# A change to a kernel

A Trainium2 kernel in raw Bass. Each change is traced through the code before it is run; then its result is given, and at the end why.

## The inputs

From the reference program:

~~~python
D_MODEL = 1024
BATCH = 1
SEQ = 1024
DEPTH = 1
DEC_BATCH = 8
DEC_SEQ = 1
PAST_LEN = 4096
PAGE_SIZE = 128
SWA_CONFIGS = ((128, 1), (512, 4), (2048, 16))
N_SWA_GROUPS = 3
SWA_HEADS = 8
SWA_HEAD_DIM = 64
SWA_WIDTH = N_SWA_GROUPS * SWA_HEADS * SWA_HEAD_DIM
SWA_OUT = SWA_HEADS * SWA_HEAD_DIM
SWA_BLOCK = 128
DN_HEADS = 8
DN_DK = 128
DN_DV = 128
DN_CONV = 4
DN_CONV_DIM = DN_HEADS * (2 * DN_DK + DN_DV)
DN_CHUNK = 64
N_EXPERT_GROUPS = 4
EXPERTS_PER_GROUP = 8
N_EXPERTS = N_EXPERT_GROUPS * EXPERTS_PER_GROUP
TOP_K_IN_GROUP = 2
D_EXPERT = 512
MOE_BLOCK = 128
EPS = 1e-6
IN_SIZES = (SWA_WIDTH, SWA_WIDTH, SWA_WIDTH, DN_CONV_DIM, DN_HEADS, DN_HEADS, DN_HEADS * DN_DV, D_MODEL, D_MODEL)
IN_WIDTH = 3 * SWA_WIDTH + DN_CONV_DIM + 2 * DN_HEADS + DN_HEADS * DN_DV + 2 * D_MODEL
kernel_name = "dilated_swa_gdn_hmoe_step"
~~~

The reference program's inputs, by name, type and shape:

~~~text
x_prompt: float32 [1, 1024, 1024]
x_sample: float32 [8, 1, 1024]
cache_swa0_kv: float32 [1, 8, 128, 2, 8, 64]
cache_swa1_kv: float32 [1, 8, 512, 2, 8, 64]
cache_swa2_kv: float32 [1, 8, 2048, 2, 8, 64]
state_dn_conv: float32 [1, 8, 3, 3072]
state_dn_S: float32 [1, 8, 8, 128, 128]
ln1_g: float32 [1, 1024]
w_in: float32 [1, 1024, 10768]
q_norm_g: float32 [1, 3, 64]
k_norm_g: float32 [1, 3, 64]
dn_conv_w: float32 [1, 4, 3072]
dn_a_log: float32 [1, 8]
dn_dt_bias: float32 [1, 8]
dn_norm_g: float32 [1, 128]
w_out_a: float32 [1, 512, 1024]
w_out_b: float32 [1, 1024, 1024]
w_o: float32 [1, 1024, 1024]
ln2_g: float32 [1, 1024]
w_rg: float32 [1, 1024, 4]
b_rg: float32 [1, 4]
w_re: float32 [1, 1024, 32]
b_re: float32 [1, 32]
w_e_gate: float32 [1, 32, 1024, 512]
w_e_up: float32 [1, 32, 1024, 512]
w_e_down: float32 [1, 32, 512, 1024]
~~~

## The kernel

This version passes the check below. Parts that the changes do not touch are left out, as marked.

~~~python
from contextlib import ExitStack
import concourse.bass as bass
from concourse import mybir
F32 = mybir.dt.float32
BF16 = mybir.dt.bfloat16
I32 = mybir.dt.int32
U32 = mybir.dt.uint32
ALU = mybir.AluOpType
ACT = mybir.ActivationFunctionType
AX = mybir.AxisListType
P = 128
D = 1024
KD = D // P
SEQ = 1024
NB = 8
TOK = SEQ + NB
NT = SEQ // P
# ... lines 18 to 30 left out
NE, NGE, EPG = 32, 4, 8
# ... lines 32 to 46 left out
def bcast(ap, shape):
    return ap.to_broadcast(shape)
# ... lines 49 to 77 left out
    before = [j for j in range(n) if SLOTS[j] == SLOTS[n]]
# ... lines 79 to 87 left out
    elif kind in ("ga", "gb"):
# ... lines 89 to 106 left out
    step = Chain(pool, m.pool_step)
# ... lines 108 to 110 left out
    step(nc.gpsimd.affine_select(out=m.ident, in_=m.ident, compare_op=ALU.not_equal, fill=1.0, base=0,
                                 pattern=[[-1, P]], channel_multiplier=1))
# ... lines 113 to 115 left out
    step = Chain(dve, m.parity_ready)
# ... lines 117 to 125 left out
    step = Chain(pool, m.mask_step)
    step(nc.gpsimd.memset(m.mask_band, 0.0))
    yield
    step(nc.gpsimd.affine_select(out=m.triu, in_=m.ones, compare_op=ALU.is_ge, fill=0.0, base=0,
                                 pattern=[[1, P]], channel_multiplier=-1))
    yield
    step(nc.gpsimd.affine_select(out=m.mask_band[:, 0:P], in_=m.mask_band[:, 0:P],
                                 compare_op=ALU.is_ge, fill=NEG, base=0,
                                 pattern=[[1, P]], channel_multiplier=-1))
    yield
    step(nc.gpsimd.affine_select(out=m.mask_band[:, P:2 * P], in_=m.mask_band[:, P:2 * P],
                                 compare_op=ALU.is_ge, fill=NEG, base=0,
                                 pattern=[[-1, P]], channel_multiplier=1))
# ... lines 139 to 144 left out
    step(nc.gpsimd.affine_select(out=m.scratch_mask[:, 0:P], in_=m.scratch_mask[:, 0:P],
                                 compare_op=ALU.is_ge, fill=NEG, base=0,
                                 pattern=[[1, P]], channel_multiplier=-1))
# ... lines 148 to 234 left out
def stage_attention(nc, m):
# ... lines 236 to 244 left out
    with ExitStack() as ctx:
        def sb(name, shape, dt=F32):
            return ctx.enter_context(nc.sbuf_tensor("at_" + name, shape, dt))[:]
# ... lines 248 to 273 left out
        S = semaphores(nc, m, "at", "q_projected k_projected v_projected q_squared k_squared q_summed k_summed "
                       "q_rstd k_rstd q_scaled k_scaled q_normed k_normed v_copied q_turned k_turned qT_ready "
                       "kT_ready scores_ready masked max_ready probs_ready probs_turned pT_ready heads_done o_ready "
                       "q_mean k_mean gain_landed")
# ... lines 278 to 299 left out
        with nc.Block() as block:
# ... lines 301 to 368 left out
            def _(pe):
# ... lines 370 to 435 left out
                def scores(a, hp):
                    g, t = prompt[a]
                    first = P * (not has_prev(g, t))
                    if 4 * a + hp >= 2:
                        pe.wait_ge(S["masked"], 4 * a + hp - 1)
                    for blk in range(first // P, 2):
                        for h in range(2):
                            own = slice(64 * h, 64 * h + 64)
# ... lines 444 to 473 left out
                def turn_k(n):
                    a = number[jobs[n]]
                    pe.wait_ge(S["k_normed"], n + 1)
                    if a >= 1:
                        pe.wait_ge(S["masked"], 4 * a)
# ... lines 479 to 524 left out
            def _(dve):
                def mask_and_max(a, hp):
# ... lines 527 to 532 left out
                    first = P * (not has_prev(g, t))
                    mask = m.mask_pair if g == 2 else m.mask_band[:, first:2 * P]
                    nc.vector.tensor_tensor(prob[:, hp % 2, :, first:2 * P], sps[:, hp % 2, :, first:2 * P],
                                            bcast(mask.unsqueeze(1), [P, 2, 2 * P - first]), ALU.add
                                            ).then_inc(S["masked"], 1)
                    dve.wait_ge(S["masked"], 4 * a + hp + 1)
                    nc.vector.tensor_reduce(orow[:, a % 2, HW + 2 * hp:HW + 2 * hp + 2], prob[:, hp % 2, :, first:2 * P],
                                            AX.X, ALU.max, negate=True).then_inc(S["max_ready"], 1)
                def copy_pT(a, hp):
                    g, t = prompt[a]
                    first = P * (not has_prev(g, t))
# ... lines 544 to 589 left out
                def sample_cols(g):
                    dve.wait_ge(R["exp_done"], g + 1)
                    for w, col in enumerate((d_top[:, 0:1], d_top[:, 1:2], d_prob[:, P:P + 1])):
                        ins = nc.vector.tensor_scalar(d_cols[:, w, :], of_h, col, None, ALU.mult)
                    ins.then_inc(R["cols_ready"], 1)
# ... lines 595 to 625 left out
                def square_sum(n, which):
# ... lines 627 to 630 left out
                    nc.vector.tensor_reduce(stat[banded(t, w), w, 0, :],
                                            sq[banded(t, w), w, :].rearrange("p (h e) -> p h e", h=NH),
                                            AX.X, ALU.add).then_inc(S[which + "_summed"], 1)
# ... lines 634 to 678 left out
            def _(act):
# ... lines 680 to 694 left out
                def exps(a, hp):
                    g, t = prompt[a]
                    first = P * (not has_prev(g, t))
# ... lines 698 to 705 left out
                for att, nxt in steps:
# ... lines 707 to 727 left out
                    if att:
                        act.wait_ge(S["heads_done"], 4 * a + 4)
                        nc.scalar.activation(orow[:, a % 2, 0:HW], po[:, :], ACT.Copy).then_inc(S["o_ready"], 1)
            @block.gpsimd
            def _(pool):
                for n, (g, t) in enumerate(jobs):
                    r = rows(t)
                    for which in "kq":
                        w = "qk".index(which)
                        own = stat[banded(t, w), w]
# ... lines 738 to 756 left out
def stage_deltanet(nc, m):
    G3, C3 = 3, TOK // 3
    NC = NT
    with ExitStack() as ctx:
        def sb(name, shape, dt=F32):
            return ctx.enter_context(nc.sbuf_tensor("dn_" + name, shape, dt))[:]
        work, at = m.ring[:, 0:3, :].rearrange("p a b -> p (a b)"), [0]
# ... lines 764 to 766 left out
        cm = carve(2 * 4 * TOK).rearrange("p (a w t) -> p a w t", a=2, w=4)
        raw = carve(TOK + 3)
# ... lines 769 to 784 stand in the diff
        qs = sb("qs", [P, P])
        st_o = sb("st_o", [P, 3, NC])
        gate = sb("gate", [P, 6, NT + 1, DNH])
        beta, egc, neg_egc, kd, gcp, neg_gc, egt = (sb(x, [P, NC, DNH]) for x in
                                                    ("beta", "egc", "neg_egc", "kd", "gcp", "neg_gc", "egt"))
        bankp = [ctx.enter_context(nc.psum_tensor(f"dn_p{i}", [P, 512], F32))[:] for i in range(3)]
        x = [ctx.enter_context(nc.psum_tensor(f"dn_x{i}", [P, 4, P], F32))[:] for i in range(5)]
        baT = sqs[:, 0:2 * P + NB]
# ... lines 793 to 806 stand in the diff
        S_stored = [semaphore(nc, m, f"dn_S_stored{i}") for i in range(2)]
        for h in range(DNH):
# ... lines 809 to 812 left out
        def half(t, u):
            return t[:, 4 * u:4 * u + 4]
        def items_upto(slot):
            return -(-ITEMS * (slot + 1) // 24)
        with nc.Block() as block:
            @block.sync
            def _(sp):
# ... lines 820 to 824 left out
                for h in range(DNH):
# ... lines 826 to 833 left out
                    if h >= 1:
                        sp.wait_ge(S["S_ready"], NC * h)
                        sp.dma_start(m.p_S[h - 1], S_[:, (h - 1) % 2, :]).then_inc(S_stored[(h - 1) % 2], 16)
                sp.wait_ge(S["S_ready"], NC * DNH)
# ... lines 838 to 841 left out
            def _(pe):
# ... lines 843 to 869 left out
                def own(t, c):
# ... lines 871 to 896 left out
                def key_products(h, u):
                    k = cm[:, h % 2, 1]
                    pe.wait_ge(S["silu_done"], 3 * h + 1)
                    if u:
                        pe.wait_ge(S["U_ready"], 2 * h + 1)
                    elif h:
                        pe.wait_ge(S["Tt_updated"], 12 * h)
                        pe.wait_ge(S["M_copied"], 12 * h)
                    else:
                        pe.wait_ge(S["gates_ready"], 1)
                    for c in range(4):
                        mm = nc.tensor.matmul(x[2][:, c, :], own(k, 4 * u + c), own(k, 4 * u + c), start=True, stop=True)
# ... lines 909 to 917 left out
                        mm.then_inc(S["R_done"], 1)
                        yield
# ... lines 920 to 926 stand in the diff
                    weights = chunk(pe, m, "dn", h).rearrange("p (k w n) -> p k w n", k=KD, w=4)
                    for part in ("k", "q"):
# ... lines 929 to 946 left out
                def turn_keys_values(h, i):
                    src, u = cm[:, h % 2, 1 if i < 2 else 2], i % 2
                    if i >= 2:
                        pe.wait_ge(S["silu_done"], 3 * h + 3)
                        pe.wait_ge(S["aT_ready"], 2 * h + u + 1)
                    elif h:
                        pe.wait_ge(S["S_ready"], NC * h)
                    for c in range(4):
                        mm = nc.tensor.transpose(side_bank[u][:, c, :], own(src, 4 * u + c), m.ident)
                    mm.then_inc(S["kv_turned"], 1)
                def query_products(h, u):
                    q, k = (cm[:, h % 2, w] for w in range(2))
                    pe.wait_ge(S["kv_ready"], 4 * h + u + 1)
                    for c in range(4):
                        mm = nc.tensor.matmul(side_bank[u][:, c, :], own(k, 4 * u + c), own(q, 4 * u + c),
                                              start=True, stop=True)
                    mm.then_inc(S["QK_done"], 1)
                def turn_o(h, u):
# ... lines 965 to 967 left out
                    for c in range(4):
# ... lines 969 to 1001 stand in the diff
                        elif lev < 3:
                            query_products(h, lev - 1)
                        elif lev == 3:
                            turn_keys_values(h, 2)
                            turn_keys_values(h, 3)
# ... lines 1007 to 1012 stand in the diff
                    state = S_[:, h % 2, :]
                    if point == 0:
                        if c:
                            pe.wait_ge(S["S_ready"], n)
                        else:
# ... lines 1018 to 1021 left out
                            pe.wait_ge(S["aT_ready"], 2 * (h + 1))
                        nc.tensor.matmul(ks_ps, k, state, start=True, stop=True).then_inc(S["ks_done"], 1)
                        if n:
                            pe.wait_ge(S["o_added"], n)
                        if c == 0:
                            pe.wait_ge(S["Tt_updated"], 12 * (h + 1))
# ... lines 1028 to 1034 stand in the diff
                        pe.wait_ge(S["qs_scaled"], n + 1)
                        nc.tensor.matmul(o2_ps, aT[:, c, :], vn, start=True, stop=True).then_inc(S["o2_done"], 1)
                for h in range(-1, DNH):
# ... lines 1038 to 1040 left out
                    for c in range(NC):
# ... lines 1042 to 1054 left out
            def _(act):
# ... lines 1056 to 1068 left out
                def evacuate(h, part, j):
# ... lines 1070 to 1072 left out
                    if part == "z":
                        ins = nc.scalar.activation(cm[:, h % 2, 3, j * C3:(j + 1) * C3], bank, ACT.Silu)
                    else:
# ... lines 1076 to 1080 left out
                        ins = nc.scalar.activation(raw[:, 3 + j * C3:3 + (j + 1) * C3], bank, ACT.Copy)
                    ins.then_inc(S["evac_act"], 1)
# ... lines 1083 to 1086 left out
                def square(h, part):
# ... lines 1088 to 1091 left out
                    elif h:
                        act.wait_ge(S["TMt_done"], 12 * h)
                    nc.scalar.activation(sqs, cm[:, h % 2, WPOS[part], :], ACT.Square).then_inc(S["squared"], 1)
                def exponentiate(h, u):
                    act.wait_ge(S["gates_ready"], 1)
                    act.wait_ge(S["R_done"], 2 * h + u + 1)
                    if h:
                        act.wait_ge(S["aT_ready"], 2 * h)
                    for c in range(4 * u, 4 * u + 4):
                        nc.scalar.activation(decay[:, c, :], x[u][:, c % 4, :], ACT.Exp,
# ... lines 1102 to 1109 stand in the diff
                            act.wait_ge(S["M_done"], 12 * h + 2 * lev + u + 1)
                            if lev:
# ... lines 1112 to 1124 stand in the diff
                def recur(h, c, point):
                    n = NC * h + c
                    if point == 0:
                        act.wait_ge(S["qs_done"], n + 1)
                        if n:
                            act.wait_ge(S["o_added"], n)
                        nc.scalar.activation(qs, qs_ps, ACT.Copy, scale=egc[:, c, h:h + 1]
                                             ).then_inc(S["qs_scaled"], 1)
                    elif point == 1:
                        act.wait_ge(S["v_done"], n + 1)
                        if n:
                            act.wait_ge(S["o2_done"], n)
                        nc.scalar.activation(vn, v_ps, ACT.Copy, scale=weight[:, h % 2, c:c + 1]
                                             ).then_inc(S["vn_copied"], 1)
                def beside(h, slot):
                    if slot in (2, 4, 6):
                        evacuate(h, "k", slot // 2 - 1)
                    elif slot == 10:
# ... lines 1143 to 1180 left out
            def _(dve):
# ... lines 1182 to 1210 left out
                for a, n in ((0, 16), (1, 8)):
                    c = slice(16 * a, 16 * a + n)
# ... lines 1213 to 1221 left out
                step(nc.vector.tensor_tensor(kd, gt, gcp, ALU.subtract))
                nc.vector.tensor_copy(beta, m.beta_all[:, 0:NT]).then_inc(S["gates_stepped"], 1)
                dve.wait_ge(S["act_gates"], 8)
# ... lines 1225 to 1230 stand in the diff
                    n = 3 * h + i
                    if tap == 1:
# ... lines 1233 to 1235 left out
                    ins = nc.vector.scalar_tensor_tensor(out=conv[:, 0:SEQ], in0=raw[:, tap:tap + SEQ],
                                                         scalar=m.conv_w[:, cw, tap:tap + 1], in1=conv[:, 0:SEQ],
                                                         op0=ALU.mult, op1=ALU.add)
                    if tap < 3:
                        ins.then_inc(S["tapped"], 1)
# ... lines 1241 to 1243 left out
                    for j in range(3):
                        ins = nc.vector.scalar_tensor_tensor(out=new, in0=m.conv_state[:, cw, :, j],
                                                             scalar=m.conv_w[:, cw, j:j + 1], in1=new,
                                                             op0=ALU.mult, op1=ALU.add)
                        if j < 2:
                            step(ins)
                    ins.then_inc(S["conv_done"], 1)
                def keep_sums(h, w):
                    dve.wait_ge(S["ssq_done"], 2 * h + w + 1)
                    nc.vector.tensor_scalar(m.norm_s[:, w, h:h + 1], bankp[0][0:NB, NT:NT + 1], EPS, None, ALU.add)
                    if w:
                        nc.vector.tensor_scalar(nq[:, h % 2], bankp[0][:, 0:NT], EPS, EPS * DK, ALU.add, ALU.mult
# ... lines 1256 to 1259 left out
                    nc.vector.tensor_scalar(nk, bankp[0][:, 0:NT], EPS, None, ALU.add).then_inc(S["ssq_kept"], 1)
                    dve.wait_ge(S["ssq_kept"], 2 * h + 1)
                    step(nc.vector.reciprocal(inv_nk, nk))
                    nc.vector.tensor_tensor(weight[:, h % 2], beta[:, :, h], inv_nk, ALU.mult
                                            ).then_inc(S["weight_ready"], 1)
# ... lines 1265 to 1271 stand in the diff
                        ins = nc.vector.scalar_tensor_tensor(out=U_[:, c, :], in0=x[2][:, c - 4 * u, :],
                                                             scalar=weight[:, h % 2, c:c + 1], in1=decay[:, c, :],
# ... lines 1274 to 1283 stand in the diff
                            20: ("v", 1), 21: ("v", 2), 22: ("v", 3)}
                    if slot == 12:
                        keep_sums(h, 0)
                    elif slot == 19:
                        keep_sums(h, 1)
                    elif slot in taps:
# ... lines 1290 to 1292 left out
                    elif slot in (15, 18):
                        first_Tt(h, slot // 18)
                def keep_keys_values(h, i):
                    u = i % 2
                    dve.wait_ge(S["kv_turned"], 4 * h + i + 1)
                    if i < 2:
                        ins = nc.vector.tensor_tensor(half(Kdec, u), side_bank[u],
                                                      half(bcast(kd[:, :, h:h + 1], [P, NC, P]), u), ALU.mult)
                    else:
                        dve.wait_ge(S["root_ready"], h + 1)
                        ins = nc.vector.tensor_tensor(half(Vt, u), side_bank[u],
                                                      half(bcast(root_nk.unsqueeze(2), [P, NC, P]), u), ALU.mult)
                    ins.then_inc(S["kv_ready"], 1)
                def keep_queries(h, u):
                    dve.wait_ge(S["QK_done"], 2 * h + u + 1)
                    nc.vector.tensor_tensor(half(aT, u), side_bank[u], half(decay, u), ALU.mult
                                            ).then_inc(S["aT_ready"], 1)
# ... lines 1310 to 1315 left out
                def sum_o(h):
                    dve.wait_ge(S["o_squared"], h + 1)
                    nc.vector.tensor_reduce(st_o[:, 0, :], o_sq, AX.X, ALU.add).then_inc(S["o_summed"], 1)
                def scale_o(h):
                    dve.wait_ge(S["o_rstd"], h + 1)
                    nc.vector.tensor_tensor(o_all, o_all, bcast(st_o[:, 2, :].unsqueeze(2), [P, NC, P]), ALU.mult
                                            ).then_inc(S["o_scaled"], 1)
                def levels(h):
# ... lines 1324 to 1331 stand in the diff
                            if h:
                                sum_o(h - 1)
                        elif lev < 3:
                            keep_queries(h, lev - 1)
                            if lev == 2 and h:
                                scale_o(h - 1)
                        elif lev == 3:
                            keep_keys_values(h, 2)
                            keep_keys_values(h, 3)
                        elif lev == 4 and h:
# ... lines 1342 to 1344 left out
                def recur(h, c, point):
                    n = NC * h + c
                    state = S_[:, h % 2, :]
                    if point == 0:
                        dve.wait_ge(S["ks_done"], n + 1)
                        nc.vector.scalar_tensor_tensor(out=X, in0=ks_ps, scalar=neg_egc[:, c, h:h + 1],
                                                       in1=Vt[:, c, :], op0=ALU.mult, op1=ALU.add
                                                       ).then_inc(S["X_ready"], 1)
                    elif point == 2:
# ... lines 1354 to 1357 left out
                        dve.wait_ge(S["o2_done"], n + 1)
                        dve.wait_ge(S["qs_scaled"], n + 1)
# ... lines 1360 to 1381 left out
            def _(pool):
# ... lines 1383 to 1395 left out
                def root(h):
                    pool.wait_ge(S["ssq_kept"], 2 * h + 1)
# ... lines 1398 to 1419 stand in the diff
                    step(nc.gpsimd.tensor_tensor(st_o[:, 1, :], st_o[:, 1, :], nq[:, h % 2], ALU.add))
                    nc.gpsimd.tensor_tensor(st_o[:, 2, :], st_o[:, 1, :], m.minus_half[:, 0:NC], ALU.pow
                                            ).then_inc(S["o_rstd"], 1)
                for h in range(-1, DNH):
                    if h + 1 < DNH:
                        g = h + 1
# ... lines 1426 to 1445 stand in the diff
def stage_decode_deltanet(nc, m):
    HB = DNH * NB
    with ExitStack() as ctx:
        def sb(name, shape, dt=F32):
            return ctx.enter_context(nc.sbuf_tensor("dd_" + name, shape, dt))[:]
        def ps(name, shape):
            return ctx.enter_context(nc.psum_tensor("dd_" + name, shape, F32))[:]
        state = [m.ring[:, j, :].rearrange("p (b h v) -> p b h v", b=4, h=DNH) for j in SLOTS_S]
# ... lines 1454 to 1465 left out
        S = semaphores(nc, m, "dd", "diag_ready gates_spread eg_ready step qk_spread multiplied vnew_ready v_spread "
                       "outer_ready S_ready squares_summed mean_ready rstd_ready tails_turned tails_copied")
# ... lines 1468 to 1584 left out
def stage_mix(nc, m):
    with ExitStack() as ctx:
        def sb(name, shape, dt=F32):
            return ctx.enter_context(nc.sbuf_tensor("mx_" + name, shape, dt))[:]
# ... lines 1589 to 1596 left out
        ya_ps = ctx.enter_context(nc.psum_tensor("mx_ya", [P, 512], F32))[:]
        oA_ps = ctx.enter_context(nc.psum_tensor("mx_oA", [P, 4, P], F32))[:]
        S = semaphores(nc, m, "mx", "ln_done lse_ready exp_done merge_step oA_ready oA_turned oAT_ready "
                       "product_done gate_ready ya_done part_done gated mix_ready zeros_ready y_cleared")
# ... lines 1601 to 1619 left out
        with nc.Block() as block:
# ... lines 1621 to 1700 left out
            def _(act):
# ... lines 1702 to 1707 left out
                def keep_oA(t):
# ... lines 1709 to 1713 left out
                    nc.scalar.activation(oAT[:, j % 2, :, at:at + r], oA_ps[:, :, 0:r], ACT.Copy).then_inc(S["oAT_ready"], 1)
# ... lines 1715 to 1732 left out
            def _(dve):
# ... lines 1734 to 1762 left out
                def mix(n):
# ... lines 1764 to 1772 left out
                    for dst, a, b in outs:
                        ins = nc.vector.tensor_tensor(dst, ya_ps[:, a:b], gates[:, 1, a:b], ALU.mult)
# ... lines 1775 to 1777 left out
                    for dst, a, b in outs:
                        ins = nc.vector.tensor_tensor(dst, dst, part[:, n % 2, a:b], ALU.add)
# ... lines 1780 to 1791 left out
def stage_residual(nc, m):
    with ExitStack() as ctx:
        def sb(name, shape, dt=F32):
            return ctx.enter_context(nc.sbuf_tensor("rs_" + name, shape, dt))[:]
# ... lines 1796 to 1802 left out
        S = semaphores(nc, m, "rs", "x1_done x1_ready squared mean_ready rstd_ready h_ready h_turned hT_ready "
                       "logits_done logits_ready zeroed")
# ... lines 1805 to 1929 left out
CE = mybir.EngineType
# ... lines 1931 to 1933 left out
def stage_route(nc, m):
    T = NT + 1
    with ExitStack() as ctx:
        def sb(name, shape, dt=F32):
            return ctx.enter_context(nc.sbuf_tensor("rt_" + name, shape, dt))[:]
# ... lines 1939 to 1952 left out
        one = [sb(f"one{i}", [P, T, EPG]) for i in range(2)]
        value = [sb(f"value{i}", [P, T]) for i in range(2)]
        hot = [sb(f"hot{i}", [P, T, NE]) for i in range(2)]
        both = sb("both", [P, T, NE])
        e2, s2, pg = (sb(x, [P, T]) for x in ("e2", "s2", "pg"))
        before = sb("before", [P, T + 1, NE])
        over = sb("over", [P, NE, 9, 2])
        blocks = sb("blocks", [P, 2, NE])
        sums = [sb(f"sums{i}", [P, 2, 16 + NE]) for i in range(2)]
        ends = sums[1][:, :, 16:16 + NE]
        first = sb("first", [P, 2, NE])
# ... lines 1964 to 1983 left out
        S = semaphores(nc, m, "rt", "iotas step exp_done shifted second_ready pool_step consts hots_ready ranked "
                       "begun_ready owners_counted owners_ready one_hots_ready tokens_placed")
        lg = m.logits[:, :, 0:4]
        le_all = m.logits[:, :, 4:36].rearrange("p t (g e) -> p t g e", g=NGE)
        with nc.Block() as block:
            @block.sync
            def _(sp):
                sp.wait_ge(S["owners_ready"], 1)
                first = nc.values_load(m.block_expert[0:1, 0:1], engines=(CE.SP,), min_val=0, max_val=NE - 1)
# ... lines 1993 to 2143 left out
def stage_experts(nc, m):
    HEAVY_ROWS, LIGHT_ROWS = P, LIGHT
    rows_of = (HEAVY_ROWS, LIGHT_ROWS)
    with ExitStack() as ctx:
        def sb(name, shape, dt=F32):
            return ctx.enter_context(nc.sbuf_tensor("ex_" + name, shape, dt))[:]
# ... lines 2150 to 2162 left out
        S = semaphores(nc, m, "ex", "gate_done up_done down_done x_turned xT_ready silu_done hid_ready hid_turned "
                       "hidT_ready y_copied column_ready fetch_next all_stored x_padded")
# ... lines 2165 to 2391 left out
def build(nc, a, out):
# ... lines 2393 to 2423 left out
    with ctx:
        def sb(name, shape, dt=F32):
            return ctx.enter_context(nc.sbuf_tensor(name, shape, dt))[:]
        m.hT = sb("hT", [P, KD, TOK])
        m.ring = sb("ring", [P, RING, SLOT])
        m.ident, m.ones, m.triu = (sb(x, [P, P]) for x in ("ident", "ones", "triu"))
# ... lines 2430 to 2456 left out
        at = m.conv_state.rearrange("p c b i -> p (c b i)")[:, 36 * (NT + 1):]
# ... lines 2458 to 2508 left out
~~~

## The check

Each version is built for the chip and then run in the instruction-level simulator with its race detector on. The run must end, and the outputs must be finite and agree with the reference within bounds. A version can fail by a data race, a semaphore race, a deadlock, NaN or inf, wrong values, a read of memory that it has not written, or a refusal by the build. The simulator fills memory that was never written with NaN and refuses most reads of bytes that still belong to an earlier tile.

## Change 1, to the kernel above

~~~diff
--- before.py
+++ after.py
@@ -769,16 +769,23 @@
         conv = carve(TOK)
         decay = carve(1024).rearrange("p (c k) -> p c k", c=NC)
         spare = m.ring[:, 5, :].rearrange("p (a c k) -> p a c k", a=4, c=NC)
-        aT, U_, Us, T = (spare[:, i] for i in range(4))
-        Tts = [sb(f"Tt{i}", [P, NC, P]) for i in range(2)]
+        aT, U_ = (spare[:, i] for i in range(2))
+        Us = [m.ring[:, 5, 2048 + 512 * i:2560 + 512 * i].rearrange("p (c k) -> p c k", c=NC) for i in range(2)]
+        T, Ttb = (m.ring[:, 5, 3072 + 512 * i:3584 + 512 * i].rearrange("p (c k) -> p c k", c=NC) for i in range(2))
+        Tt = sb("Tt", [P, NC, P])
+        Uc = sb("Uc", [P, NC, 64])
+        is_hi = sb("is_hi", [P, 1])
+        lo, hi = slice(0, 64), slice(64, P)
+        QUADS = (lo, hi)
         Vt, Kdec, o_all = (sb(n, [P, NC, P]) for n in ("Vt", "Kdec", "o_all"))
         sqs = sb("sqs", [P, TOK])
-        M = sqs[:, 0:NC * P].rearrange("p (c k) -> p c k", c=NC)
+        M = sqs[:, 0:NC * 64].rearrange("p (c k) -> p c k", c=NC)
         o_sq = conv[:, 0:NC * P].rearrange("p (c k) -> p c k", c=NC)
         nk, inv_nk, root_nk = (sb(n, [P, NC]) for n in ("nk", "inv_nk", "root_nk"))
         nq, weight = (sb(n, [P, 2, NC]) for n in ("nq", "weight"))
         plus_half = sb("plus_half", [P, NC])
-        level = sb("level", [P, 7, P])
+        level = sb("level", [P, 6, P])
+        blocks = sb("blocks", [P, 7, 64])
         S_ = sb("S", [P, 2, P])
         X = sb("X", [P, P])
         vn = sb("vn", [P, P])
@@ -793,14 +800,15 @@
         conv_rows = m.oBT.rearrange("p h t -> p (h t)")[0:28, 0:24 * P]
         conv_ps = [x[i].rearrange("p c k -> p (c k)").rearrange("p (w r) -> p w r", w=16) for i in (3, 4)]
         side_bank = [x[4], bankp[2].rearrange("p (c k) -> p c k", c=4)]
-        turn_bank = [b.rearrange("p (c k) -> p c k", c=4) for b in bankp[0:2]]
+        xq = [b.rearrange("p c k -> p (c k)")[:, 0:256].rearrange("p (c k) -> p c k", c=4) for b in x[0:4]]
+        TM_ps = [b[:, 0:256].rearrange("p (c k) -> p c k", c=4) for b in bankp[0:2]]
         ks_ps, v_ps, ds_ps = (x[4][:, i, :] for i in range(3))
         qs_ps, o2_ps = (x[3][:, i, :] for i in range(2))
         S = semaphores(nc, m, "dn", "ba_done gates_stepped dve_step g_ready gc_done act_gates gates_ready projected "
                        "evac_act ssq_done ssq_kept weight_ready root_ready tap0 conv_done silu_done squared "
                        "R_done decay_ready KK_done U_ready QK_done kv_turned kv_ready "
-                       "aT_ready turned_T Tt_ready T_ready Us_ready M_done M_copied TMt_done "
-                       "Tt_updated ks_done qs_done X_ready qs_scaled v_done vn_copied o2_done "
+                       "aT_ready turned_T Tt_ready T_ready Us_ready M_done M_copied TMt_done blocks_ready "
+                       "Uc_ready T_updated Tt_updated ks_done qs_done X_ready qs_scaled v_done vn_copied o2_done "
                        "ds_done S_ready o_added o_squared o_summed o_rstd o_scaled o_turned oT_ready "
                        "tails_kept pool_step raw_zero tapped S_zero ba_zero ba_kept ba_turned rows_landed conv_turned "
                        "conv_ready")
@@ -920,7 +928,9 @@
                 def turn_first(h, u):
                     pe.wait_ge(S["Tt_ready"], 2 * h + u + 1)
                     for c in range(4):
-                        mm = nc.tensor.transpose(x[u][:, c, :], Tts[h % 2][:, 4 * u + c, :], m.ident)
+                        for q in QUADS:
+                            mm = nc.tensor.matmul(xq[u][q, c, :], Ttb[q, 4 * u + c, :], blocks[q, 6, :],
+                                                  start=True, stop=True)
                     mm.then_inc(S["turned_T"], 1)
                     yield
                 def head(h):
@@ -969,33 +979,34 @@
                         mm = nc.tensor.transpose(side_bank[u][:, c, :], o_all[:, 4 * u + c, :], m.ident)
                     mm.then_inc(S["o_turned"], 1)
                 def levels(h):
-                    Tt = Tts[h % 2]
                     if h:
                         pe.wait_ge(S["o_added"], NC * h)
                     pe.wait_ge(S["evac_act"], 12 * (h + 1))
-                    for lev in range(6):
+                    for lev in range(5):
+                        pe.wait_ge(S["Us_ready"], 5 * h + lev + 1)
                         for u in range(2):
-                            pe.wait_ge(S["Us_ready"], 12 * h + 2 * lev + u + 1)
-                            pe.wait_ge(S["T_ready"], 12 * h + 2 * lev + u + 1)
+                            if lev:
+                                pe.wait_ge(S["T_updated"], 10 * h + 2 * (lev - 1) + u + 1)
+                            else:
+                                pe.wait_ge(S["T_ready"], 2 * h + u + 1)
                             for c in range(4):
-                                mm = nc.tensor.matmul(x[u][:, c, :], Us[:, 4 * u + c, :], T[:, 4 * u + c, :],
-                                                      start=True, stop=True)
+                                for q in QUADS:
+                                    mm = nc.tensor.matmul(xq[u][q, c, :], Us[lev % 2][q, 4 * u + c, :],
+                                                          T[q, 4 * u + c, :], start=True, stop=True)
                             mm.then_inc(S["M_done"], 1)
                         for u in range(2):
                             pe.wait_ge(S["M_copied"], 12 * h + 2 * lev + u + 1)
                             if lev:
                                 pe.wait_ge(S["Tt_updated"], 12 * h + 2 * (lev - 1) + u + 1)
                             for c in range(4):
-                                mm = nc.tensor.matmul(x[2 + u][:, c, :], M[:, 4 * u + c, :], Tt[:, 4 * u + c, :],
-                                                      start=True, stop=True)
+                                for q in QUADS:
+                                    nc.tensor.matmul(TM_ps[u][q, c, :], Ttb[q, 4 * u + c, :], M[q, 4 * u + c, :],
+                                                     start=True, stop=True)
+                            for c in range(4):
+                                for q in QUADS:
+                                    mm = nc.tensor.matmul(xq[2 + u][q, c, :], M[q, 4 * u + c, :], Ttb[q, 4 * u + c, :],
+                                                          start=True, stop=True)
                             mm.then_inc(S["TMt_done"], 1)
-                        if lev == 5:
-                            return
-                        for u in range(2):
-                            pe.wait_ge(S["Tt_updated"], 12 * h + 2 * lev + u + 1)
-                            for c in range(4):
-                                mm = nc.tensor.transpose(turn_bank[u][:, c, :], Tt[:, 4 * u + c, :], m.ident)
-                            mm.then_inc(S["turned_T"], 1)
                         if lev == 0:
                             turn_keys_values(h, 0)
                             turn_keys_values(h, 1)
@@ -1007,6 +1018,19 @@
                         elif h:
                             turn_o(h - 1, 0)
                             turn_o(h - 1, 1)
+                    for u in range(2):
+                        pe.wait_ge(S["T_updated"], 10 * h + 8 + u + 1)
+                        for c in range(4):
+                            mm = nc.tensor.matmul(xq[u][hi, c, :], U_[lo, 4 * u + c, hi], T[lo, 4 * u + c, :],
+                                                  start=True, stop=True)
+                        mm.then_inc(S["M_done"], 1)
+                    for u in range(2):
+                        pe.wait_ge(S["M_copied"], 12 * h + 10 + u + 1)
+                        pe.wait_ge(S["Tt_updated"], 12 * h + 8 + u + 1)
+                        for c in range(4):
+                            mm = nc.tensor.matmul(xq[2 + u][lo, c, :], M[hi, 4 * u + c, :],
+                                                  Tt[hi, 4 * u + c, hi], start=True, stop=True)
+                        mm.then_inc(S["TMt_done"], 1)
                 def recur(h, c, point):
                     q, k = (cm[:, h % 2, w, c * P:(c + 1) * P] for w in range(2))
                     n = NC * h + c
@@ -1028,7 +1052,7 @@
                         nc.tensor.matmul(qs_ps, q, state, start=True, stop=True).then_inc(S["qs_done"], 1)
                     elif point == 1:
                         pe.wait_ge(S["X_ready"], n + 1)
-                        nc.tensor.matmul(v_ps, Tts[h % 2][:, c, :], X, start=True, stop=True).then_inc(S["v_done"], 1)
+                        nc.tensor.matmul(v_ps, Tt[:, c, :], X, start=True, stop=True).then_inc(S["v_done"], 1)
                     else:
                         pe.wait_ge(S["vn_copied"], n + 1)
                         nc.tensor.matmul(ds_ps, Kdec[:, c, :], vn, start=True, stop=True).then_inc(S["ds_done"], 1)
@@ -1102,8 +1126,8 @@
                                              bias=neg_gc[:, c, h:h + 1]).then_inc(S["decay_ready"], 1)
                 def first_T(h):
                     for u in range(2):
-                        act.wait_ge(S["turned_T"], 12 * h + u + 1)
-                        nc.scalar.activation(half(T, u), x[u], ACT.Copy).then_inc(S["T_ready"], 1)
+                        act.wait_ge(S["turned_T"], 2 * h + u + 1)
+                        nc.scalar.activation(half(T, u), xq[u], ACT.Copy).then_inc(S["T_ready"], 1)
                 def levels(h):
                     for lev in range(6):
                         for u in range(2):
@@ -1112,13 +1136,10 @@
                                 act.wait_ge(S["TMt_done"], 12 * h + 2 * (lev - 1) + u + 1)
                             else:
                                 act.wait_ge(S["ssq_done"], 2 * (h + 1))
-                            nc.scalar.activation(half(M, u), x[u], ACT.Copy).then_inc(S["M_copied"], 1)
+                            own = slice(0, P) if lev < 5 else hi
+                            nc.scalar.activation(half(M, u)[own], xq[u][own], ACT.Copy).then_inc(S["M_copied"], 1)
                         if lev == 0 and h:
                             square_o(h - 1)
-                        if lev < 5:
-                            for u in range(2):
-                                act.wait_ge(S["turned_T"], 12 * h + 2 * (lev + 1) + u + 1)
-                                nc.scalar.activation(half(T, u), turn_bank[u], ACT.Copy).then_inc(S["T_ready"], 1)
                 def square_o(h):
                     act.wait_ge(S["o_added"], NC * (h + 1))
                     nc.scalar.activation(o_sq, o_all, ACT.Square).then_inc(S["o_squared"], 1)
@@ -1225,6 +1246,7 @@
                 dve.wait_ge(S["gates_stepped"], 2)
                 nc.vector.tensor_scalar(neg_egc, egc, -1.0, None, ALU.mult).then_inc(S["gates_ready"], 1)
                 dve.wait_ge(S["gates_ready"], 1)
+                dve.wait_ge(S["blocks_ready"], 2)
                 def conv_taps(h, part, tap):
                     i = W_ORDER.index(part)
                     cw = 8 * WPOS[part] + h
@@ -1265,7 +1287,7 @@
                     dve.wait_ge(S["weight_ready"], h + 1)
                 def lower(h, u):
                     if h:
-                        dve.wait_ge(S["Us_ready"], 12 * h)
+                        dve.wait_ge(S["M_done"], 12 * h)
                     dve.wait_ge(S["KK_done"], 2 * h + u + 1)
                     dve.wait_ge(S["decay_ready"], 8 * h + 4 * (u + 1))
                     for c in range(4 * u, 4 * u + 4):
@@ -1274,10 +1296,15 @@
                                                              op0=ALU.mult, op1=ALU.mult)
                     ins.then_inc(S["U_ready"], 1)
                 def first_Tt(h, u):
-                    Tt = half(Tts[h % 2], u)
+                    first = half(Ttb, u)
                     dve.wait_ge(S["U_ready"], 2 * h + u + 1)
-                    step(nc.vector.tensor_tensor(Tt, half(U_, u), bcast(level[:, 0, :].unsqueeze(1), [P, 4, P]), ALU.mult))
-                    nc.vector.tensor_tensor(Tt, bcast(m.ident.unsqueeze(1), [P, 4, P]), Tt, ALU.subtract
+                    nc.vector.scalar_tensor_tensor(out=half(Uc, u), in0=half(U_, u)[:, :, hi], scalar=is_hi[:, 0:1],
+                                                   in1=half(U_, u)[:, :, lo], op0=ALU.mult, op1=ALU.add
+                                                   ).then_inc(S["Uc_ready"], 1)
+                    dve.wait_ge(S["Uc_ready"], 2 * h + u + 1)
+                    step(nc.vector.tensor_tensor(first, half(Uc, u), bcast(blocks[:, 0, :].unsqueeze(1), [P, 4, 64]),
+                                                 ALU.mult))
+                    nc.vector.tensor_tensor(first, bcast(blocks[:, 6, :].unsqueeze(1), [P, 4, 64]), first, ALU.subtract
                                             ).then_inc(S["Tt_ready"], 1)
                 def beside(h, slot):
                     taps = {7: ("k", 1), 8: ("k", 2), 9: ("k", 3), 13: ("q", 1), 14: ("q", 2), 15: ("q", 3),
@@ -1324,8 +1351,21 @@
                     for lev in range(6):
                         for u in range(2):
                             dve.wait_ge(S["TMt_done"], 12 * h + 2 * lev + u + 1)
-                            nc.vector.tensor_tensor(half(Tts[h % 2], u), half(Tts[h % 2], u), x[2 + u], ALU.subtract
-                                                    ).then_inc(S["Tt_updated"], 1)
+                            full = half(Tt, u)
+                            if lev < 4:
+                                nc.vector.tensor_tensor(half(T, u), half(T, u), TM_ps[u], ALU.subtract
+                                                        ).then_inc(S["T_updated"], 1)
+                                nc.vector.tensor_tensor(half(Ttb, u), half(Ttb, u), xq[2 + u], ALU.subtract
+                                                        ).then_inc(S["Tt_updated"], 1)
+                            elif lev == 4:
+                                nc.vector.tensor_tensor(half(T, u)[lo], half(T, u)[lo], TM_ps[u][lo], ALU.subtract
+                                                        ).then_inc(S["T_updated"], 1)
+                                for q in QUADS:
+                                    ins = nc.vector.tensor_tensor(full[q, :, q], half(Ttb, u)[q], xq[2 + u][q], ALU.subtract)
+                                ins.then_inc(S["Tt_updated"], 1)
+                            else:
+                                nc.vector.tensor_scalar(full[lo, :, hi], xq[2 + u][lo], -1.0, None, ALU.mult
+                                                        ).then_inc(S["Tt_updated"], 1)
                         if lev == 0:
                             keep_keys_values(h, 0)
                             keep_keys_values(h, 1)
@@ -1398,22 +1438,31 @@
                     if h:
                         pool.wait_ge(S["kv_ready"], 4 * h)
                     nc.gpsimd.tensor_tensor(root_nk, nk, plus_half, ALU.pow).then_inc(S["root_ready"], 1)
-                def masked(h, lev, u):
-                    n = 12 * h + 2 * lev + u
+                def masked(h, lev):
                     if lev == 0:
-                        pool.wait_ge(S["U_ready"], 2 * h + u + 1)
-                    if n >= 2:
-                        pool.wait_ge(S["M_done"], n - 1)
-                    nc.gpsimd.tensor_tensor(half(Us, u), half(U_, u), bcast(level[:, 1 + lev, :].unsqueeze(1), [P, 4, P]),
+                        pool.wait_ge(S["Uc_ready"], 2 * h + 2)
+                    if lev >= 2:
+                        pool.wait_ge(S["M_done"], 12 * h + 2 * (lev - 2) + 2)
+                    elif h:
+                        pool.wait_ge(S["M_done"], 12 * (h - 1) + (10 if lev == 0 else 8))
+                    nc.gpsimd.tensor_tensor(Us[lev % 2], Uc, bcast(blocks[:, 1 + lev, :].unsqueeze(1), [P, NC, 64]),
                                             ALU.mult).then_inc(S["Us_ready"], 1)
+                step(nc.gpsimd.memset(Tt, 0.0))
+                step(nc.gpsimd.memset(is_hi, 0.0))
+                step(nc.gpsimd.memset(is_hi[hi], 1.0))
                 step(nc.gpsimd.memset(level, 0.0))
-                for lev, s in enumerate((1, 2, 4, 8, 16, 32, 64)):
+                for lev, s in enumerate((1, 2, 4, 8, 16, 32)):
                     view = level[:, lev, :].rearrange("p (b x r) -> p b x r", x=2, r=s)[:, :, 1, :]
                     step(nc.gpsimd.memset(view, 1.0))
                     step(nc.gpsimd.affine_select(out=view, in_=view, compare_op=ALU.is_ge, fill=0.0, base=0,
                                                  pattern=[[-2 * s, P // (2 * s)], [0, s]], channel_multiplier=1))
                     step(nc.gpsimd.affine_select(out=view, in_=view, compare_op=ALU.is_ge, fill=0.0, base=s - 1,
                                                  pattern=[[2 * s, P // (2 * s)], [0, s]], channel_multiplier=-1))
+                nc.gpsimd.tensor_tensor(blocks[:, 0:6, :], level[:, :, lo], level[:, :, hi], ALU.add
+                                        ).then_inc(S["blocks_ready"], 1)
+                nc.gpsimd.tensor_tensor(blocks[:, 6, :], m.ident[:, lo], m.ident[:, hi], ALU.add
+                                        ).then_inc(S["blocks_ready"], 1)
+                pool.wait_ge(S["blocks_ready"], 2)
                 def rstd_o(h):
                     pool.wait_ge(S["o_summed"], h + 1)
                     step(nc.gpsimd.tensor_scalar(st_o[:, 1, :], st_o[:, 0, :], 1.0 / DK, None, ALU.mult))
@@ -1426,20 +1475,17 @@
                         tap0(g, "k")
                         tap0(g, "q")
                         root(g)
-                        masked(g, 0, 0)
-                        masked(g, 0, 1)
+                        masked(g, 0)
                         tap0(g, "v")
                         pool.wait_ge(S["silu_done"], 3 * g + 3)
                         pool.wait_ge(S["evac_act"], 12 * g + 12)
                         step(nc.gpsimd.tensor_copy(m.dn_s[:, :, g, :], cm[:, g % 2, :, SEQ:TOK]))
-                        masked(g, 1, 0)
-                        masked(g, 1, 1)
+                        masked(g, 1)
                     if h >= 0:
                         rstd_o(h)
                     if h + 1 < DNH:
-                        for lev in range(2, 6):
-                            for u in range(2):
-                                masked(h + 1, lev, u)
+                        for lev in range(2, 5):
+                            masked(h + 1, lev)
                 norms = m.norm_s.rearrange("p w h -> p (w h)")
                 pool.wait_ge(S["ssq_kept"], 2 * DNH)
                 step(nc.gpsimd.tensor_tensor(norms, norms, m.minus_half[0:NB, 0:2 * DNH], ALU.pow))
~~~

### Trace

1. Hunks in order.
 - Allocation: `Us` becomes two [P, NC, 64] buffers. `T`, `Ttb` are half-width, one full `Tt` replaces two `Tts`, and `Uc`, `is_hi` and `blocks` are new. `M` shrinks to 512 columns of `sqs`.
 - PSUM and semaphores: `xq` covers 256 columns of x[0..3] and `TM_ps` covers bankp[0:2], replacing `turn_bank`. Semaphores gain `blocks_ready`, `Uc_ready`, `T_updated`.
 - PE: `turn_first` by matmul against `blocks[q, 6, :]`; five block levels plus a sixth lo/hi step; recurrence reads `Tt`.
 - ACT: `first_T` waits `2 * h + u + 1`; `levels` no longer copies T.
 - DVE: a `blocks_ready` wait; `lower` waits `M_done`; `first_Tt` builds `Uc` and `Ttb`; `levels` updates T and Ttb.
 - Pool: `masked(h, lev)` is full width; memsets and `blocks`; the calling loop changes.

2. Space. Ring slot 5 held 4 × 8 × 128 = 4096 floats. Now `aT` and `U_` take 0..2047, `Us` 2048..3071, T 3072..3583, Ttb 3584..4095: disjoint and inside. Per partition, one Tt less frees 4096 bytes and level frees 512; Uc adds 2048, blocks 1792, is_hi a padded few. The total does not grow materially.

3. Algebra. `matmul(out, lhsT, rhs)` gives lhsT.T @ rhs, so M = Usᵀ T. `TM_ps` = Ttbᵀ M = T Usᵀ T, and T − TM is the transpose of Tt − Tt Us Tt. `xq[2+u]` = Mᵀ Ttb = Tt Us Tt. The two updates stay transposes of each other. `turn_first` gives Ttbᵀ I = T per 64-block.

4. Masks. Level s holds ones at row p in [2sb, 2sb+s) and columns in the odd block. For s ≤ 32 every one lies inside a diagonal 64-block, so `level[:, :, lo] + level[:, :, hi]` packs it exactly; ident packs likewise. The s = 64 mask is exactly U_[lo, hi], which the sixth step uses unmasked.

5. Does `Uc` pick up junk? For hi rows it is U_[hi, hi] + U_[hi, lo]. The second term must be zero. U_ is KK · weight · `decay`, and `keep_queries` makes `aT` as `side_bank[u]` times `half(decay, u)` with no other mask, then uses it for output. Causality therefore has to be in `decay`, zero for row > column. The R lines are left out, but the old result requires this. For lo rows, is_hi = 0 removes the hi columns.

6. Sixth step. M[hi] = U_[lo,hi]ᵀ T[lo]; out lo = M[hi]ᵀ Tt[hi,hi] = Tt_lo U Tt_hi, negated into `full[lo, :, hi]`. Operand pairs start on the same partition (0/0, then 64/64), and outputs start at 64 and 0. `Tt[hi, lo]` is only written by the memset, and stays zero for `matmul(v_ps, Tt[:, c, :], X ...)`.

7. First writers. The is_hi, Tt and level steps precede the two `blocks_ready` increments; Pool waits 2, and DVE waits 2 before any head. PE reads blocks[6] only after `Tt_ready`, which DVE issues after that wait. Tt is complete in lo/lo, hi/hi and lo/hi by `Tt_updated` 12(h+1), awaited at c == 0 before v. DVE raises `gates_ready` before its new wait, so that event cannot close a cycle.

8. Counts, h = 0. Us_ready: 5 per head, waited 1..5. M_done, M_copied, TMt_done: 10 + 2 = 12. T_updated: 8 + 2 = 10, waited 1..8 for levels 1–4 and 9, 10 for the sixth. Tt_updated: 12. T_ready and turned_T: 2. For h = 7 the last waits are T_updated 80, Us_ready 40, M_done 96, all reached exactly. Remaining printed waits on 12h (`Tt_updated`, `M_copied`, `TMt_done`) still match. Whether a left-out line waits for the old T_ready or Us_ready totals cannot be seen.

9. Reuse of Us, U_, Uc. `masked` lev 2 waits M_done 12h+2, after level 0 read Us[0]; lev 4 waits 12h+6. For the next head lev 0 waits 12(h−1)+10, covering lev 4's read, and lev 1 waits 12(h−1)+8, covering lev 3. `lower` waits M_done 12h, which includes the sixth step's read of U_; PE had already waited for all five Us_ready, so Pool has finished reading Uc.

10. Reuse of T, Ttb, Tt, M. DVE rewrites T and Ttb only after `TMt_done`, after every PE read of that level; the Trainium skill's TensorE page says matmuls start and complete in program order. The next level's DVE read of its own T and Ttb is ordered through PE's waits on `T_updated` and `Tt_updated`. ACT's `first_T` for h+1 waits turned_T, behind PE's sixth step. Single Tt: DVE writes it at lev 4 of head h+1, after TMt_done issued behind all v products of head h. M halves wait TMt_done of the preceding level.

11. Does level 0's new write to bankp[0] hit DVE's `keep_sums(h, 1)` read? Formerly the bank was written only after Tt_updated. For h ≥ 1, PE waits `o_added` NC·h, issued in DVE's last recurrence slot, after slot 19. For h = 0: Us_ready 1 implies only Uc_ready 2, slot 18, so that is not enough. `M_copied` 1 comes from ACT's levels; v's Silu must precede those on ACT, since PE's lev 3 waits silu_done 3h+3 and the printed ACT levels hold no Silu. That Silu consumes v's convolution, DVE slot 22, after slot 19. The order holds. Projections are covered by `evac_act` 12(h+1).

12. Other banks. TM_ps[u] is rewritten only after M_copied of the next level, behind T_updated. xq[u] at lev 0 waits T_ready; later M writes follow M_copied. xq[2+u] waits Tt_updated. After lev 4, PE waits T_updated 10h+9 and 10h+10, so bankp is read before the next head projects.

13. Do lo and hi matmuls, two row tiles, collide in one bank? Outputs are partitions 0–63 and 64–127. The PSUM page quotes AWS against different row tiles in one bank at once, but its measured error is for one bank × quadrant; here the quadrants differ. In the sixth step the row tile changes for a quadrant (rows lo to output hi), yet T_updated and M_copied separate it from level 4. `start=True` clears bits only; nothing accumulates.

14. Deadlock on Pool: `masked(g, 0)` now waits for slot 18 before `tap0(g, "v")`. DVE needs that tap first at slot 20, and `first_Tt` at 18 waits only for DVE's own increments, so no cycle. `rstd_o(h)` precedes masked lev 2 of h+1, while lev 0 and 1 are already queued, enough for `sum_o`.

15. Operands: DVE ops with a PSUM input have just one; `scalar_tensor_tensor` has SBUF inputs and scalar all starting at partition 0. The lev 4 hi copy starts at 64 in every operand. Pool touches no PSUM.

16. Weighing: no fault found in the printed lines. The riskiest access is the level-0 write of `TM_ps[0]`, closed by `pe.wait_ge(S["M_copied"], ...)` through ACT's Silu order. Residual doubt lies in left-out waits and in row tiles sharing a bank. The forecast is a pass.

Verdict before the run: it passes the check (chance of passing: 82 in 100).

### Result

The version passed the check. It also gave the right result on a Trainium2 chip.

## Why change 1 passed

A near version failed with a data race:

~~~text
RaceCondition: Serialization hazard (Pool instruction with Q7 core 4 reading SBUF partitions 64-79 then Pool instruction with Q7 core 0 reading SBUF partitions 64-79): the earlier instruction is Pool instruction #204 and engine Pool is only synchronized with Pool instructions through #202 when the current instruction issues; two Q7 cores both reading, or both writing, the same 16 SBUF partitions at the same time can corrupt data and hang the Pool engine (seen on trn2 hardware). Make the Pool engine wait for the earlier instruction's completion before it issues the current one.
Earlier instruction:
[cut]
~~~

From that version to this one (the hunks that bear on the fault; 5 others are left out):

~~~diff
--- before.py
+++ after.py
@@ -773,5 +773,7 @@
         Us = [m.ring[:, 5, 2048 + 512 * i:2560 + 512 * i].rearrange("p (c k) -> p c k", c=NC) for i in range(2)]
         T, Ttb = (m.ring[:, 5, 3072 + 512 * i:3584 + 512 * i].rearrange("p (c k) -> p c k", c=NC) for i in range(2))
-        Tts = [sb(f"Tt{i}", [P, NC, P]) for i in range(2)]
+        Tt = sb("Tt", [P, NC, P])
+        Uc = sb("Uc", [P, NC, 64])
+        is_hi = sb("is_hi", [P, 1])
         lo, hi = slice(0, 64), slice(64, P)
         QUADS = (lo, hi)
@@ -1295,11 +1297,13 @@
                     ins.then_inc(S["U_ready"], 1)
                 def first_Tt(h, u):
-                    Tt = half(Ttb, u)
+                    first = half(Ttb, u)
                     dve.wait_ge(S["U_ready"], 2 * h + u + 1)
-                    for q in QUADS:
-                        ins = nc.vector.tensor_tensor(Tt[q], half(U_, u)[q, :, q],
-                                                      bcast(blocks[q, 0, :].unsqueeze(1), [64, 4, 64]), ALU.mult)
-                    step(ins)
-                    nc.vector.tensor_tensor(Tt, bcast(blocks[:, 6, :].unsqueeze(1), [P, 4, 64]), Tt, ALU.subtract
+                    nc.vector.scalar_tensor_tensor(out=half(Uc, u), in0=half(U_, u)[:, :, hi], scalar=is_hi[:, 0:1],
+                                                   in1=half(U_, u)[:, :, lo], op0=ALU.mult, op1=ALU.add
+                                                   ).then_inc(S["Uc_ready"], 1)
+                    dve.wait_ge(S["Uc_ready"], 2 * h + u + 1)
+                    step(nc.vector.tensor_tensor(first, half(Uc, u), bcast(blocks[:, 0, :].unsqueeze(1), [P, 4, 64]),
+                                                 ALU.mult))
+                    nc.vector.tensor_tensor(first, bcast(blocks[:, 6, :].unsqueeze(1), [P, 4, 64]), first, ALU.subtract
                                             ).then_inc(S["Tt_ready"], 1)
                 def beside(h, slot):
@@ -1437,14 +1441,14 @@
                 def masked(h, lev):
                     if lev == 0:
-                        pool.wait_ge(S["U_ready"], 2 * h + 2)
+                        pool.wait_ge(S["Uc_ready"], 2 * h + 2)
                     if lev >= 2:
                         pool.wait_ge(S["M_done"], 12 * h + 2 * (lev - 2) + 2)
                     elif h:
                         pool.wait_ge(S["M_done"], 12 * (h - 1) + (10 if lev == 0 else 8))
-                    for q in QUADS:
-                        nc.gpsimd.tensor_tensor(Us[lev % 2][q], U_[q, :, q], bcast(blocks[q, 1 + lev, :].unsqueeze(1), [64, NC, 64]),
-                                                ALU.mult).then_inc(S["Us_ready"], 1)
-                for t in Tts:
-                    step(nc.gpsimd.memset(t[hi, :, lo], 0.0))
+                    nc.gpsimd.tensor_tensor(Us[lev % 2], Uc, bcast(blocks[:, 1 + lev, :].unsqueeze(1), [P, NC, 64]),
+                                            ALU.mult).then_inc(S["Us_ready"], 1)
+                step(nc.gpsimd.memset(Tt, 0.0))
+                step(nc.gpsimd.memset(is_hi, 0.0))
+                step(nc.gpsimd.memset(is_hi[hi], 1.0))
                 step(nc.gpsimd.memset(level, 0.0))
                 for lev, s in enumerate((1, 2, 4, 8, 16, 32)):
~~~

The deciding rule comes from the message: two Q7 cores must not both read, or both write, the same 16 partitions unless Pool waits in between. A Pool compute instruction counts its cores from its operand's start partition.

The place that could break is `masked`. The near version looped `for q in QUADS` over `U_[q, :, q]` and `blocks[q, 1 + lev, :]`. Its `hi` instruction starts at partition 64, so core 0 reads 64-79. A Pool instruction that reads all 128 partitions reads them with core 4. The message does not name the pair. The `hi` product is the only Pool read in the printed hunks that starts at 64; the earlier read is likely `root`'s `nc.gpsimd.tensor_tensor(root_nk, nk, plus_half, ALU.pow)`. The wait between them, on `U_ready`, is raised by the vector engine, whose printed wait on `root_ready` comes only later, in `keep_keys_values`, so it does not order Pool behind `root`.

This version has DVE pack the diagonal blocks into `Uc` with `is_hi`. Pool then issues one `tensor_tensor(Us[lev % 2], Uc, ...)` from partition 0, so each core keeps its own 16 partitions. Before change 1 the split was `half(Us, u)`, along chunks rather than partitions, also starting at 0. The one partition-64 Pool access that the printed change adds, `memset(is_hi[hi], 1.0)`, sits inside `step`, whose body is not printed; it presumably waits for completion.

The trace in hindsight. The forecast was right. The pass rests on steps 8 to 12, whose counts hold on recounting: 5 `Us_ready`, 10 `T_updated` and 12 `Tt_updated` per head.

The risk shown by the near version was never tested. Step 15 checks start partitions for DVE, but for Pool says only "Pool touches no PSUM". Step 7 orders `is_hi` by first writer, not by Q7 core.

Step 5 infers the zero block from the old result, since the lines that would make it are left out. Step 11 partly infers ACT's order, and step 8 leaves unseen waits open. The pass settles these for this run, and the correct chip result agrees with step 13 on row tiles sharing a bank in different quadrants.

To carry over. When a change splits a Pool instruction by partition range, compare start partitions with neighbouring Pool instructions: a start of 64 beside an operand that runs from 0 past partition 63 puts different Q7 cores on the same partitions, and where both read or both write them Pool needs an explicit drain or a wait from which the earlier Pool instruction's completion follows, directly or through another engine's wait.
